# A change to a kernel

A Trainium2 kernel in raw Bass. Each change is traced through the code before it is run; then its result is given, and at the end why.

## The inputs

From the reference program:

~~~python
D_MODEL = 1024
BATCH = 1
SEQ = 128
DEPTH = 2
DEC_BATCH = 1
DEC_SEQ = 256
PAST_LEN = 128
GRID_W = 64
D_CONV = 512
CONV_K = 31
N_HEADS = 8
QK_NOPE = 64
QK_ROPE = 32
QK_DIM = QK_NOPE + QK_ROPE
V_DIM = 64
Q_LORA = 256
KV_LORA = 128
N_GROUPS = 4
EXPERTS_PER_GROUP = 4
N_EXPERTS = N_GROUPS * EXPERTS_PER_GROUP
TOP_K_IN_GROUP = 2
D_EXPERT = 256
ROPE_BASE = 10000.0
Q_BLOCK = 128
EPS = 1e-6
IN_W = 2 * D_CONV + Q_LORA + KV_LORA + QK_ROPE + 2 * D_MODEL
kernel_name = 'hybrid_conv_mla_hmoe_diffusion_step'
~~~

The reference program's inputs, by name, type and shape:

~~~text
x_prompt: float32 [1, 128, 1024]
x_sample: float32 [1, 256, 1024]
cache_ckv: float32 [1, 2, 128, 128]
cache_krope: float32 [1, 2, 128, 32]
c: float32 [1, 1024]
c_ctx: float32 [1024]
w_ada: float32 [2, 1024, 6144]
b_ada: float32 [2, 6144]
norm1: float32 [2, 1024]
w_in: float32 [2, 1024, 3488]
q_lora_norm: float32 [2, 256]
w_uq: float32 [2, 256, 768]
kv_lora_norm: float32 [2, 128]
w_ukv: float32 [2, 128, 1024]
q_norm: float32 [2, 96]
k_norm: float32 [2, 96]
w_o: float32 [2, 512, 1024]
conv_dw: float32 [2, 31, 512]
conv_dw_b: float32 [2, 512]
conv_ln_g: float32 [2, 512]
conv_ln_b: float32 [2, 512]
w_pw2: float32 [2, 512, 1024]
w_out: float32 [2, 1024, 1024]
norm2: float32 [2, 1024]
w_group: float32 [2, 1024, 4]
b_group: float32 [2, 4]
w_expert: float32 [2, 1024, 16]
b_expert: float32 [2, 16]
w1: float32 [2, 16, 1024, 256]
w3: float32 [2, 16, 1024, 256]
w2: float32 [2, 16, 256, 1024]
~~~

## The kernel

This version passes the check below. Parts that the changes do not touch are left out, as marked.

~~~python
from contextlib import ExitStack
import numpy as np
import concourse.bass as bass
from concourse import mybir
F32 = mybir.dt.float32
I32 = mybir.dt.int32
F32R = mybir.dt.float32r
ALU = mybir.AluOpType
ACT = mybir.ActivationFunctionType
AX_X = mybir.AxisListType.X
P = 128
LAYERS = 2
D = 1024
KD = D // P
CTX, LAT, PAST = 128, 256, 128
TOK = CTX + LAT
# ... lines 17 to 20 left out
DC = 512
KC = DC // P
TAPS = 31
HALF = TAPS // 2
H, NOPE, ROPE, VD = 8, 64, 32, 64
# ... lines 26 to 31 stand in the diff
EPS = 1e-6
U_CTX = HALF
U_LAT = HALF + CTX + HALF
U_W = U_LAT + LAT + HALF
Z_W = U_W - 2 * HALF
Z_LAT = CTX + HALF
UNIT = 2048
SLOTS = 6
ADA_UNITS = 6 * D * KD // UNIT
ADA_FIRST = 2 * D * KD // UNIT
ADA_COLS = UNIT // KD
def pre_stream():
# ... lines 44 to 55 stand in the diff
            out += [(name, c), ("next", next(nxt))]
    return out
PRE = pre_stream()
PRE_AT = {e: n for n, e in enumerate(PRE)}
PRE_UNITS = len(PRE)
GROUP_UNITS = 3 * EPG
SPLIT = [e for e in PRE if e[0] in ("lat", "glu", "gate", "wo", "pw2", "wout")]
SPLIT_AT = {e: n for n, e in enumerate(SPLIT)}
PRE_SPLITS = len(SPLIT)
EARLY_SPLITS = SPLIT_AT[("wo", 0)]
PRE_PLACES, MOE_PLACES = 3, 4
# ... lines 67 to 79 left out
C_ID, C_ONE, C_TRI, C_SLOT, C_SEL, C_ROPE, C_ORD, C_ADA = 0, 128, 256, 384, 512, 514, 514 + 64, 514 + 68
# ... lines 81 to 84 left out
EXPERT_STEPS = [("split", 3), ("split", 4), ("places", 0), ("gate", 0), ("split", 5), ("turn", 0), ("split", 6),
                ("gate", 1), ("split", 7), ("split", 8), ("turn", 1), ("split", 9), ("gate", 2), ("split", 10),
                ("turn", 2), ("split", 11), ("gate", 3), ("split", 12), ("turn", 3), ("split", 13), ("gather", 0),
                ("split", 14), ("sum", 0), ("sum", 1), ("gather", 1)]
BACK_BANKS = (6, 4, 0, 1, 7, 5, 6, 4)
# ... lines 90 to 100 stand in the diff
        if bank is None:
            bank = add.next
            add.next = (add.next + 1) % add.banks
        jobs.append((name, index, bank, taker))
    turning = []
    def add_ada(entry):
        if turning:
            add("adaT", turning.pop(), "dve")
        if entry is not None:
            add("ada", entry, "dve")
            turning.append(entry)
    add.next, add.banks = 0, 8
    add("ss", 0, "act")
    for t in range(TT):
        add("lat", t, "dve")
# ... lines 116 to 141 stand in the diff
        if i >= 2:
# ... lines 143 to 151 stand in the diff
    for c in range(4):
        add("oT", c, "dve")
    for name, units, per in (("wo", 2, 4), ("pw2", 2, 4), ("wout", 4, 2)):
# ... lines 155 to 161 stand in the diff
    for j in range(2 * TT):
        add("hrow", j, "dve")
        if j == RANK_AFTER:
# ... lines 165 to 167 left out
JOB = {(n, i): k for k, (n, i, _, _) in enumerate(JOBS)}
FULL_JOBS = [j for j in JOBS if j[0] != "o"]
FULL = {(n, i): k for k, (n, i, _, _) in enumerate(FULL_JOBS)}
# ... lines 171 to 177 left out
def build(nc, wfirst, wpre, wmoe, x0, cond, par_in, const_in, x_out, ckv_out, kr_out):
    ctx = ExitStack()
    with ctx:
        def sem(name):
            return ctx.enter_context(nc.semaphore(name))
# ... lines 183 to 196 left out
        def v3(a, c):
            return a.rearrange("p (c n) -> p c n", c=c)
# ... lines 199 to 206 left out
        mod = v3(place("mod", 48 * 2), 48)
        amp = place("amp", 2 * KD * 2).rearrange("p (w c s) -> p w c s", w=2, c=KD)
        rs = place("rs", Z_W)
# ... lines 210 to 213 left out
        rounds, before = counts[0:1, 0:LAYERS], counts[0:1, LAYERS:2 * LAYERS + 1]
        h_hi = v3(place("h_hi", KD * TOK, F32R), KD)
        h_lo = v3(place("h_lo", KD * TOK, F32R), KD)
# ... lines 217 to 239 left out
        w_hi = [place(f"w_hi{n}", UNIT, F32R, at=att_at + 4 * 2 * UNIT * n) for n in range(PRE_PLACES)]
        w_lo = [place(f"w_lo{n}", UNIT, F32R, at=att_at + 4 * (2 * n + 1) * UNIT) for n in range(PRE_PLACES)]
# ... lines 242 to 305 left out
        ones = const[:, C_ONE:C_ONE + P]
# ... lines 307 to 313 left out
            return par[:, a:b]
        route_w = pf("route_w").rearrange("p (c n) -> p c n", c=KD)
        dw = pf("dw").rearrange("p (c n) -> p c n", c=KC)
# ... lines 317 to 322 stand in the diff
        set_up = sem("set_up")
        settled = sem("settled")
        cond_ready = sem("cond_ready")
# ... lines 326 to 333 left out
        gain2_ready = sem("gain2_ready")
        h_raw = sem("h_raw")
        h_hi_done = sem("h_hi_done")
# ... lines 337 to 344 left out
        layer_set = sem("layer_set")
        psum_full = sem("psum_full")
        taken = {"act": sem("psum_taken_by_act"), "dve": sem("psum_taken_by_dve")}
        sq_ready = sem("sq_ready")
        xn_ready = sem("xn_ready")
        h_ready = sem("h_ready")
# ... lines 351 to 356 left out
        conv_done = sem("conv_done")
# ... lines 358 to 400 left out
        def wait_full(eng, l, name, index=0):
            eng.wait_ge(psum_full, l * len(FULL_JOBS) + (FULL[(name, index)] + 1))
# ... lines 403 to 411 left out
        def make_hi(eng, base, use16, n):
            at = PRE_AT[SPLIT[n]]
            eng.wait_ge(w_landed[pre_slot(at)], use16 + turns_in(at))
            if n >= PRE_PLACES and n < EARLY_SPLITS or n >= EARLY_SPLITS + PRE_PLACES:
                eng.wait_ge(split_used, base + (n - PRE_PLACES + 1))
            nc.scalar.activation(w_hi[n % PRE_PLACES], slot(pre_slot(at)), ACT.Copy).then_inc(split_hi, 1)
        def make_lo(eng, base, n):
            eng.wait_ge(split_hi, base + (n + 1))
            nc.vector.tensor_tensor(w_lo[n % PRE_PLACES], slot(pre_slot(PRE_AT[SPLIT[n]])),
                                    w_hi[n % PRE_PLACES].bitcast(F32), ALU.subtract).then_inc(split_lo, 1)
        def lower(out, whole, leading):
            return nc.vector.tensor_tensor(out, whole, leading.bitcast(F32), ALU.subtract)
        block = ctx.enter_context(nc.Block())
        @block.sync
# ... lines 426 to 436 stand in the diff
                done = rounds_before(sp, l)
                base = splits_before(sp, l, done)
                raw_base = sp.snap(l * n_raw)
                for n, e in enumerate(PRE):
                    if n < SLOTS:
                        sp.wait_ge(raw_used, raw_base + (ADA_FIRST - SLOTS + n + 1))
                        sp.wait_ge(split_lo, base + 1)
                    elif PRE[n - SLOTS] in SPLIT_AT:
                        sp.wait_ge(split_lo, base + (SPLIT_AT[PRE[n - SLOTS]] + 2))
                    else:
                        raw = sum(e not in SPLIT_AT for e in PRE[:n - SLOTS + 1])
                        sp.wait_ge(raw_used, raw_base + (ADA_FIRST + raw))
                    sp.dma_start(slot(pre_slot(n)), wpre[l, n]).then_inc(w_landed[pre_slot(n)], 16)
                def experts(i, g, layers_first=False):
                    split_base = splits_before(sp, l, i)
                    if layers_first:
                        sp.wait_ge(raw_used, raw_base + (ADA_FIRST + n_raw))
                        settle(sp)
                    for m in range(GROUP_UNITS):
                        back = 0 if layers_first and m < SLOTS else m - SLOTS + 1
                        sp.wait_ge(split_lo, split_base + (PRE_SPLITS + back + 1))
                        sp.dma_start(slot(pre_slot(m)), wmoe[l, g, m]).then_inc(w_landed[pre_slot(m)], 16)
# ... lines 459 to 461 left out
                sp.wait_ge(routed, l + 1)
# ... lines 463 to 470 left out
            sp.wait_ge(x_moe, total * KD + 1)
            sp.dma_start(x_out, x[:, :, :]).then_inc(x_stored, 16)
            sp.wait_ge(x_stored, 16)
            sp.wait_ge(ckv_stored, 32 * LAYERS)
        @block.gpsimd
        def _(pool):
            pool.dma_start(par, par_in[0]).then_inc(par_loaded, 16)
            with pool.Fori(0, LAYERS) as l:
                pool.wait_ge(ckv_ready, l + 1)
                pool.dma_start(ckv_out[l], ckvT[:, 0:CTX]).then_inc(ckv_stored, 16)
# ... lines 481 to 485 left out
        def _(pe):
# ... lines 487 to 498 left out
            def product(out, lhs, rhs):
                n = len(lhs)
                for i in range(n):
                    m = mm(out, lhs[i], rhs[i], start=(i == 0), stop=(i == n - 1))
                    if i == 0 and n > 1:
                        first(m)
                return m
            def split_product(out, lhs, rhs, start=True, stop=True):
                n = len(lhs)
                for i, ((lh, ll), (rh, rl)) in enumerate(zip(lhs, rhs)):
                    for j, (a, b) in enumerate(((lh, rh), (lh, rl), (ll, rh))):
                        m = mm(out, a, b, start=(start and i == 0 and j == 0), stop=(stop and i == n - 1 and j == 2))
                        if i == 0 and j == 0:
                            first(m)
                return m
# ... lines 514 to 522 left out
            def ada_columns(out, place):
                for c in range(2):
                    m = mm(out[:, 2 * c:2 * c + 2], ada_rows[:, place, c * P:(c + 1) * P], sel, start=True, stop=True)
# ... lines 526 to 532 stand in the diff
                    pe.wait_ge(w_landed[n % SLOTS], 16 * (n // SLOTS + 1))
                    if n >= 2:
                        pe.wait_ge(ada_taken, n - 1)
                    ada_rows_of(slot(n % SLOTS), ps[:, n % 2, :]).then_inc(ada_full, 1)
                if n:
# ... lines 538 to 540 left out
                    held.append(raw_used)
                    ada_columns(ps[:, 2 + n % 2, :], (n - 1) % 2).then_inc(adaT_full, 1)
            assert not held
            with pe.Fori(0, LAYERS) as l:
# ... lines 545 to 549 left out
                def begin(name, index=0):
                    j = JOB[(name, index)]
                    bank = JOBS[j][2]
                    for n, i, b, _ in reversed(JOBS[:j]):
                        if b == bank:
                            wait_taken(pe, l, n, i)
                            break
                    return ps[:, bank, :]
                def raw_unit(kind, c):
# ... lines 559 to 568 stand in the diff
                def ada(entry):
                    if stage:
                        last = stage.pop()
                        out = begin("adaT", last)
                        wait_taken(pe, l, "ada", last)
                        ada_columns(out, JOB_ADA[last] % 2).then_inc(psum_full, 1)
                    if entry is not None:
                        w = raw_unit(*entry)
                        out = begin("ada", entry)
                        ada_rows_of(w, out).then_inc(psum_full, 1)
                        held.append(raw_used)
                        stage.append(entry)
                def square_sum(which):
                    out = begin("ss", which)
                    for c in range(KD):
                        pe.wait_ge(sq_ready, l * 2 * KD + (which * KD + c + 1))
                        m = mm(out[:, 0:TOK], ones, h[:, c, :], start=(c == 0), stop=(c == KD - 1))
                        if c == 0:
# ... lines 587 to 601 stand in the diff
                    w = split_unit("glu", c, KD)
                    for half, name in enumerate(("glu_a", "glu_b")):
# ... lines 604 to 610 stand in the diff
                        wait_taken(pe, l, "lat", TT - 1)
                    transposes(out, [cq[:, t, c * P:(c + 1) * P] if c < 2 else ckv[:, t, :] for t in range(TT)]
                               ).then_inc(psum_full, 1)
                for c in range(KD):
                    w = split_unit("gate", c, KD)
                    for half in range(2):
# ... lines 617 to 624 stand in the diff
                    t, half = divmod(j, 2)
                    out = begin("q", j)
                    if j == 0:
                        wait_taken(pe, l, "latT", 1)
                    n = H * QK // 2
                    product(out[:, 0:n], [cqT[:, c, t * P:(t + 1) * P] for c in range(2)],
                            [w[:, c * H * QK + half * n:c * H * QK + (half + 1) * n] for c in range(2)]
                            ).then_inc(psum_full, 1)
                held.append(raw_used)
                w = raw_unit("ukv", 0)
                for t in range(KT):
                    for half, name in enumerate(("k", "v")):
                        out = begin(name, t)
                        if t == 0 and half == 0:
                            wait_taken(pe, l, "latT", 2)
# ... lines 640 to 654 stand in the diff
                    if i == 0:
                        wait_taken(pe, l, "kT", H - 1)
                    keys = kT[0:QK, hd, 0:CTX] if t == 0 else kT[0:QK, hd, CTX:KEYS]
                    n = CTX if t == 0 else LAT + PAST
                    product(out[:, 0:n], [qT[0:QK, hd, t * P:(t + 1) * P]], [keys]).then_inc(psum_full, 1)
                def weigh(i):
                    hd, t = divmod(i, TT)
                    n = 1 if t == 0 else KT - 1
                    out = begin("pT", i)
# ... lines 664 to 666 left out
                    m.then_inc(psum_full, 1)
# ... lines 668 to 679 left out
                for i in range(H * TT + 2):
# ... lines 681 to 686 left out
                        last = turned
                    if i == 12:
                        out = begin("var")
# ... lines 690 to 699 stand in the diff
                        wait_taken(pe, l, "o", TT - 1)
                    transposes(out, [o[:, t, c * P:(c + 1) * P] for t in range(TT)]).then_inc(psum_full, 1)
                def widen(name, units, rhs, wait):
                    per = KD // units
                    for n in range(units):
                        w = split_unit(name, n, len(rhs))
                        for c in range(per):
                            out = begin(name, n * per + c)
                            if n + c == 0:
# ... lines 709 to 715 stand in the diff
                ada(None)
# ... lines 717 to 723 stand in the diff
                m.then_inc(psum_full, 1)
                for j in range(2 * TT):
                    t, half = divmod(j, 2)
                    out = begin("hrow", j)
                    transposes(out, [h[:, half * 4 + b, t * P:(t + 1) * P] for b in range(4)]).then_inc(psum_full, 1)
                    if j == RANK_AFTER:
                        out = begin("rank")
                        pe.wait_ge(onehot_ready, l + 1)
                        for t in range(TT + 1):
                            n = min(t + 1, TT)
                            m = product(out[:, t * 4:t * 4 + 4], [tri if j == t else ones for j in range(n)],
                                        [oh_g[:, j, :] for j in range(n)])
                        m.then_inc(psum_full, 1)
# ... lines 737 to 757 left out
                def group_round(i, last):
                    mbase = pe.snap(splits_before(pe, l, i) + PRE_SPLITS)
                    nxt = pe.snap(i + 1)
                    def up(e, half):
# ... lines 762 to 767 left out
                        hi, lo = v3(w_hi[m % MOE_PLACES], 4), v3(w_lo[m % MOE_PLACES], 4)
# ... lines 769 to 782 left out
                    def down(e):
# ... lines 784 to 786 left out
                        hi, lo = v3(w_hi[m % MOE_PLACES], 2), v3(w_lo[m % MOE_PLACES], 2)
# ... lines 788 to 822 left out
                with pe.Fori(0, n) as p:
                    i0 = pe.snap(done + p * GROUPS)
                    pe.wait_ge(x_moe, i0 * KD + 1)
# ... lines 826 to 829 left out
                    group_round(pe.snap(i0 + (GROUPS - 1)), last=True)
        @block.scalar
        def _(act):
            af = nc.scalar.activation
# ... lines 834 to 837 left out
                act.wait_ge(act_order, count[0])
            def rewind():
# ... lines 840 to 852 stand in the diff
                def norm(which):
                    for c in range(KD):
                        if which == 1:
                            wait_taken(act, l, "wout", c)
                        af(h[:, c, :], x[:, c, :], ACT.Square).then_inc(sq_ready, 1)
                    if which == 0:
                        hi(0)
                        hi(1)
                    wait_full(act, l, "ss", which)
                    af(rs[:, 0:TOK], ps_of("ss", which)[:, 0:TOK], ACT.Sqrt, bias=eps[:, 0:1],
                       scale=1.0 / D).then_inc(taken["act"], 1)
# ... lines 864 to 879 stand in the diff
                    wait_full(act, l, "lat", t)
                    src = ps_of("lat", t)
                    for n, (a, b) in enumerate(((0, QL), (QL, QL + KVL), (QL + KVL, QL + KVL + ROPE))):
                        dst = lat_ss[:, n * 3 + t:n * 3 + t + 1] if n < 2 else kr_ss[:, t:t + 1]
                        af(unused[:, t, a:b], src[:, a:b], ACT.Square, accum_out=dst)
                chain(af(unused[:, TT, 0:ROPE], pf("cache_kr"), ACT.Square, accum_out=kr_ss[:, TT:TT + 1]))
                af(lat_r[:, 0:3], lat_ss[:, 0:3], ACT.Sqrt, bias=eps[:, 0:1], scale=1.0 / QL)
                af(lat_r[:, 3:6], lat_ss[:, 3:6], ACT.Sqrt, bias=eps[:, 0:1], scale=1.0 / KVL).then_inc(lat_rms, 1)
                hi(3)
                hi(4)
                for c in range(KC):
# ... lines 891 to 893 left out
                    af(sig[:, c % 2, :], ps_of("glu_b", c)[:, 0:TOK], ACT.Sigmoid).then_inc(taken["act"], 1)
                    hi(5 + c)
                for c in range(2 * KD):
                    wait_full(act, l, "gate", c)
                    af(gates[:, c, :], ps_of("gate", c)[:, 0:TOK], ACT.Sigmoid).then_inc(taken["act"], 1)
# ... lines 899 to 901 left out
                for j in range(2 * TT):
# ... lines 903 to 907 left out
                    af(scratch[:, n_sq % 2, 0:H * QK // 2], src, ACT.Square).then_inc(squared, 1)
# ... lines 909 to 912 left out
                af(head_r[:, 0:24], head_ss[:, 0:24], ACT.Sqrt, bias=eps[:, 1:2], scale=1.0).then_inc(head_rooted, 1)
                for t in range(KT):
# ... lines 915 to 917 left out
                    af(scratch[:, n_sq % 2, :], src, ACT.Square).then_inc(squared, 1)
                    af(k[:, t, :, 0:NOPE], src.rearrange("p (h d) -> p h d", h=H), ACT.Copy).then_inc(taken["act"], 1)
                    n_sq += 1
                    wait_full(act, l, "v", t)
                    af(v[:, t, :], ps_of("v", t), ACT.Copy).then_inc(taken["act"], 1)
                act.wait_ge(head_summed, l * 2 + 2)
                af(head_r[:, 0:32], head_ss[:, 0:32], ACT.Sqrt, bias=eps[:, 0:1], scale=1.0 / QK).then_inc(head_rooted, 1)
                for hd in range(H):
                    wait_full(act, l, "qT", hd)
                    af(qT[0:QK, hd, :], ps_of("qT", hd)[0:QK, 0:TOK], ACT.Copy).then_inc(taken["act"], 1)
                for hd in range(H):
                    wait_full(act, l, "kT", hd)
                    af(kT[0:QK, hd, :], ps_of("kT", hd)[0:QK, :], ACT.Copy).then_inc(taken["act"], 1)
                wait_taken(act, l, "mean")
                af(u[:, :, HALF:HALF + Z_W], z[:, :, :], ACT.Square).then_inc(z_squared, 1)
# ... lines 933 to 940 left out
                def copy_pT(i):
# ... lines 942 to 944 left out
                    af(probsT[:, i % 2, 0:n], ps_of("pT", i)[:, 0:n], ACT.Copy).then_inc(taken["act"], 1)
# ... lines 946 to 956 left out
                for c in range(4):
                    wait_full(act, l, "oT", c)
                    af(oT_hi[:, c, :], ps_of("oT", c)[:, 0:TOK], ACT.Copy).then_inc(oT_hi_done, 1)
# ... lines 960 to 965 left out
                for c in range(KC):
                    af(cT_hi[:, c, 0:CTX], z[:, c, 0:CTX], ACT.Copy)
                    af(cT_hi[:, c, CTX:TOK], z[:, c, Z_LAT:Z_W], ACT.Copy).then_inc(cT_hi_done, 1)
                hi(EARLY_SPLITS + 3)
                hi(EARLY_SPLITS + 4)
                for c in range(KD):
                    act.wait_ge(sum_raw, l * KD + (c + 1))
                    af(h_hi[:, c, :], gates[:, c, :], ACT.Copy).then_inc(sum_hi_done, 1)
# ... lines 974 to 978 left out
                for j in range(2 * TT):
                    t, half = divmod(j, 2)
                    if j == 3:
                        act.wait_ge(ex_in, l + 1)
                        af(ex, ex, ACT.Exp).then_inc(ex_out, 1)
                    wait_full(act, l, "hrow", j)
                    af(hrow_hi[:, t, half * 512:(half + 1) * 512], ps_of("hrow", j), ACT.Copy).then_inc(hrow_hi_done, 1)
# ... lines 986 to 990 left out
                def gathered(i, half):
                    act.wait_ge(hg_full, i * 3 + (half + 1))
                    af(hg_hi[:, 4 * half:4 * half + 4, :], v3(ps[:, 4 + half, :], 4), ACT.Copy).then_inc(hg_hi_done, 1)
                def make_hi_of(i):
                    mbase = act.snap(splits_before(act, l, i) + PRE_SPLITS)
                    m16 = act.snap(landed16(act, l, i) + 16 * (PRE_UNITS // SLOTS))
                    def hi(m):
                        act.wait_ge(w_landed[pre_slot(m)], m16 + turns_in(m))
                        act.wait_ge(split_used, mbase + (m - MOE_PLACES + 1))
                        af(w_hi[m % MOE_PLACES], slot(pre_slot(m)), ACT.Copy).then_inc(split_hi, 1)
                    return hi
                def group_round(i, last):
                    hi = make_hi_of(i)
                    nxt = act.snap(i + 1)
                    def places(_):
                        act.wait_ge(pickT_full, i + 1)
                        af(pickT, ps[:, 6, 0:TOK], ACT.Copy).then_inc(pickT_taken, 1)
                    def silu(e):
# ... lines 1009 to 1011 left out
                        af(hs[:, e % 2, :], ps[:, 2 + e % 2, 0:FE], ACT.Silu).then_inc(silu_done, 1)
                    def hT(e):
# ... lines 1014 to 1016 left out
                        af(hT_hi[:, e % 2, :, :], v3(ps[:, 6 + e % 2, 0:FE], 2), ACT.Copy).then_inc(hT_hi_done, 1)
                    def total(half):
                        act.wait_ge(w2_done, i * EPG + EPG)
                        af(y_hi[:, half * 512:(half + 1) * 512], ps[:, half, :], ACT.Copy).then_inc(y_hi_done, 1)
# ... lines 1021 to 1025 left out
                with act.Fori(0, n) as p:
                    i0 = act.snap(done + p * GROUPS)
                    hi = make_hi_of(i0)
# ... lines 1029 to 1037 left out
        def _(dve):
            vt = nc.vector.tensor_tensor
            vs = nc.vector.tensor_scalar
            stt = nc.vector.scalar_tensor_tensor
# ... lines 1042 to 1052 left out
                dve.sem_clear(dve_order)
                count[0] = 0
            mark(nc.vector.memset(eps[:, 0:1], EPS))
# ... lines 1056 to 1062 stand in the diff
            def add_bias(out, src, bias):
                return vt(out, v3(src, 2), bias.unsqueeze(2).broadcast_to([P, 2, 2]), ALU.add)
            for n in range(ADA_FIRST + 1):
# ... lines 1066 to 1077 left out
            with dve.Fori(0, LAYERS) as l:
# ... lines 1079 to 1085 left out
                gain(0, "norm1").then_inc(layer_set, 1)
                def lo(n):
                    make_lo(dve, base, n)
                stage = []
                def ada(entry):
                    if stage:
                        kind, n = last = stage.pop()
                        wait_full(dve, l, "adaT", last)
                        c = 2 * n
                        out = mod[:, c:c + 2, :] if kind == "ada" else mod_next[:, c:c + 2, :]
                        b0 = c - 16 if kind == "ada" else 32 + c
                        add_bias(out, ps_of("adaT", last)[:, 0:4], pf("b_ada")[:, b0:b0 + 2]).then_inc(taken["dve"], 1)
                    if entry is not None:
                        wait_full(dve, l, "ada", entry)
                        order = JOB_ADA[entry]
                        if order >= 2:
                            wait_full(dve, l, "adaT", ADA_ORDER[order - 2])
                        copy(ada_rows[:, order % 2, :], ps_of("ada", entry)[:, 0:ADA_COLS]).then_inc(taken["dve"], 1)
                        stage.append(entry)
                def norm(which):
# ... lines 1106 to 1118 stand in the diff
                chain(nc.vector.reciprocal(lat_r, lat_r))
                for t in range(TT):
                    src = ps_of("lat", t)
                    vs(cq[:, t, :], src[:, 0:QL], lat_r[:, t:t + 1], None, ALU.mult)
                    vs(ckv[:, t, :], src[:, QL:QL + KVL], lat_r[:, 3 + t:4 + t], None, ALU.mult)
                    copy(kr[:, t, :], src[:, QL + KVL:QL + KVL + ROPE]).then_inc(taken["dve"], 1)
                mark(copy(kr[:, TT, :], pf("cache_kr")))
                lo(3)
                lo(4)
                taps_done = [0] * KC
                last_tap = [0] * KC
                def conv_taps(chunks, n):
                    for _ in range(n):
# ... lines 1132 to 1139 left out
                        else:
                            dve.wait_ge(dve_order, last_tap[c])
                            m = stt(z[:, c, :], src, dw[:, c, tap:tap + 1], z[:, c, :], ALU.mult, ALU.add)
                        taps_done[c] += 1
                        if sum(taps_done) == KC * TAPS:
                            m.then_inc(conv_done, 1)
                        else:
                            last_tap[c] = mark(m)
                for c in range(KC):
                    wait_full(dve, l, "glu_a", c)
                    wait_taken(dve, l, "glu_b", c)
                    src = ps_of("glu_a", c)
# ... lines 1152 to 1159 stand in the diff
                    wait_full(dve, l, "latT", c)
                    part = pf("q_lora")[:, c:c + 1] if c < 2 else pf("kv_lora")
                    dst = cqT[:, c, :] if c < 2 else ckvT[:, 0:TOK]
                    vs(dst, ps_of("latT", c)[:, 0:TOK], part, None, ALU.mult).then_inc(taken["dve"], 1)
                wait_taken(dve, l, "latT", 2)
                nc.vector.memset(most, 0.0).then_inc(ckv_ready, 1)
# ... lines 1166 to 1173 stand in the diff
                    return a.unsqueeze(2).broadcast_to([P, a.shape[1], n])
                def bc_row(a, heads):
                    return a.unsqueeze(1).broadcast_to([P, heads, a.shape[1]])
                def rotate(rows, tile):
                    part = rows[:, :, NOPE:QK].rearrange("p h (a s f) -> p h a s f", a=2, s=2)
# ... lines 1179 to 1182 left out
                    vt(tmp[0], x1, cos, ALU.mult)
# ... lines 1184 to 1211 left out
                vt(hs4, hs4, kr_ss.unsqueeze(2).broadcast_to([P, KT, H]), ALU.add).then_inc(head_summed, 1)
# ... lines 1213 to 1231 left out
                wait_full(dve, l, "mean")
# ... lines 1233 to 1246 left out
                for i in range(H * TT + 2):
# ... lines 1248 to 1251 left out
                    if i == 14:
                        wait_taken(dve, l, "var")
                        chain(nc.vector.reciprocal(rs[:, :], rs[:, :]))
# ... lines 1255 to 1263 stand in the diff
                    vt(o[:, t, :].rearrange("p (h d) -> p h d", h=H), ps[:, 5 + t, :].rearrange("p (h d) -> p h d", h=H),
                       bc_head(row_sum[:, t * H:(t + 1) * H], VD), ALU.mult).then_inc(taken["dve"], 1)
                lo(EARLY_SPLITS)
                dve.wait_ge(ckv_stored, l * 32 + 32)
                for c in range(4):
                    dve.wait_ge(oT_hi_done, l * 4 + (c + 1))
                    lower(oT_lo[:, c, :], ps_of("oT", c)[:, 0:TOK], oT_hi[:, c, :]).then_inc(taken["dve"], 1)
                lo(EARLY_SPLITS + 1)
                lo(EARLY_SPLITS + 2)
                for c in range(KC):
                    dve.wait_ge(cT_hi_done, l * KC + (c + 1))
                    lower(cT_lo[:, c, 0:CTX], z[:, c, 0:CTX], cT_hi[:, c, 0:CTX])
                    m = lower(cT_lo[:, c, CTX:TOK], z[:, c, Z_LAT:Z_W], cT_hi[:, c, CTX:TOK])
                m.then_inc(conv_act, 1)
                splits = iter(range(EARLY_SPLITS + 3, PRE_SPLITS))
                for c in range(KD):
                    wait_full(dve, l, "wo", c)
                    vt(gates[:, KD + c, :], gates[:, KD + c, :], ps_of("wo", c)[:, 0:TOK], ALU.mult
# ... lines 1282 to 1288 stand in the diff
                for c in range(KD):
                    wait_full(dve, l, "pw2", c)
                    vt(gates[:, c, :], gates[:, c, :], ps_of("pw2", c)[:, 0:TOK], ALU.mult).then_inc(taken["dve"], 1)
                    wait_taken(dve, l, "pw2", c)
                    vt(gates[:, c, :], gates[:, c, :], gates[:, KD + c, :], ALU.add).then_inc(sum_raw, 1)
                    if c:
                        finish_sum(c - 1)
                    if c % 4 == 3:
# ... lines 1297 to 1303 stand in the diff
                        m = stt(x[:, c, a:b], ps_of("wout", c)[:, a:b], mod[:, 16 + c, st:st + 1], x[:, c, a:b],
                                ALU.mult, ALU.add)
                    m.then_inc(taken["dve"], 1)
                    if c % 2:
# ... lines 1308 to 1315 stand in the diff
                    return a.unsqueeze(2).broadcast_to([P, TT, 4])
                def one_hot(dst, src, m):
                    chain(vt(tie, src, b4(m), ALU.is_ge))
                    chain(stt(tie, tie, -8.0, order4.unsqueeze(1).broadcast_to([P, TT, 4]), ALU.mult, ALU.add))
                    chain(nc.vector.tensor_reduce(low, tie, AX_X, ALU.min))
                    return vt(dst, tie, b4(low), ALU.is_equal)
                wait_full(dve, l, "logit")
                vt(lg, ps_of("logit")[:, 0:TT * NR].rearrange("p (t n) -> p t n", t=TT),
# ... lines 1324 to 1341 left out
                vt(ex[:, :, 4], m2, m1, ALU.subtract).then_inc(ex_in, 1)
                chain(one_hot(oh_2, e_rest, m2))
                def rows_lo(js):
                    for j in js:
# ... lines 1346 to 1348 left out
                        lower(hrow_lo[:, t, a:b], ps_of("hrow", j), hrow_hi[:, t, a:b]).then_inc(taken["dve"], 1)
# ... lines 1350 to 1388 left out
                def make_lo_of(i):
                    mbase = dve.snap(splits_before(dve, l, i) + PRE_SPLITS)
                    def lo(m):
                        dve.wait_ge(split_hi, mbase + (m + 1))
                        lower(w_lo[m % MOE_PLACES], slot(pre_slot(m)), w_hi[m % MOE_PLACES]).then_inc(split_lo, 1)
                    return lo
                def group_round(i, g, last):
                    lo = make_lo_of(i)
                    nxt = dve.snap(i + 1)
                    def gated(e):
# ... lines 1399 to 1403 left out
                        stt(hm[:, e % 2, :], hs[:, e % 2, :], cwg[:, e:e + 1], ps[:, 2 + e % 2, FE:2 * FE],
                            ALU.mult, ALU.mult).then_inc(hm_ready, 1)
# ... lines 1406 to 1413 left out
                    def total(half):
                        dve.wait_ge(y_hi_done, i * 2 + (half + 1))
                        a, b = half * 512, (half + 1) * 512
                        lower(y_lo[:, a:b], ps[:, half, :], y_hi[:, a:b]).then_inc(y_dve, 1)
# ... lines 1418 to 1431 left out
                with dve.Fori(0, n) as p:
                    i0 = dve.snap(done + p * GROUPS)
                    make_pick(0)
                    lo = make_lo_of(i0)
# ... lines 1436 to 1440 left out
                    with dve.Fori(0, GROUPS - 1) as g:
                        group_round(dve.snap(i0 + g), g, last=False)
                    group_round(dve.snap(i0 + (GROUPS - 1)), None, last=True)
                    chain(vs(pos, pos, -float(P), None, ALU.add))
                    rewind()
def _fold(w, cols):
    kk, n = w.shape
    return w.reshape(kk // P, P, n // cols, cols).transpose(2, 1, 0, 3).reshape(n // cols, P, kk // P * cols)
def _unit(a):
    out = np.zeros((P, UNIT), np.float32)
    out[:, :a.shape[1]] = a
# ... lines 1452 to 1464 stand in the diff
    return np.stack([by[kind][n] for kind, n in PRE])
def _moe_units(w, l):
    w13 = np.concatenate([w["w1"][l], w["w3"][l]], axis=2)
    up = w13.reshape(EXPERTS, 2, 4, P, 2 * FE).transpose(0, 1, 3, 2, 4).reshape(EXPERTS, 2, P, UNIT)
    down = w["w2"][l].reshape(EXPERTS, 2, P, D).transpose(0, 2, 1, 3).reshape(EXPERTS, P, UNIT)
    return np.stack([np.stack([up[g * EPG + e, half] if kind == "up" else down[g * EPG + e] for kind, e, half in GROUP])
                     for g in range(GROUPS)])
def _columns(a):
    return a.reshape(-1, P).T
# ... lines 1474 to 1487 left out
    return np.concatenate([parts[n] for n, _ in _FIELDS], axis=1)
# ... lines 1489 to 1525 left out
~~~

## The check

Each version is built for the chip and then run in the instruction-level simulator with its race detector on. The run must end, and the outputs must be finite and agree with the reference within bounds. A version can fail by a data race, a semaphore race, a deadlock, NaN or inf, wrong values, a read of memory that it has not written, or a refusal by the build. The simulator fills memory that was never written with NaN and refuses most reads of bytes that still belong to an earlier tile.

## Change 1, to the kernel above

~~~diff
--- before.py
+++ after.py
@@ -26,6 +26,7 @@
 QK = NOPE + ROPE
 NF = ROPE // 4
 QL, KVL = 256, 128
+LAT_W = QL + KVL + ROPE
 GROUPS, EPG = 4, 4
 EXPERTS = GROUPS * EPG
 FE = 256
@@ -44,12 +45,10 @@
     ada = iter(range(ADA_FIRST, ADA_UNITS))
     out = [("lat", 0), ("lat", 1)]
     for c in range(KC):
-        out += [("glu", c), ("ada", next(ada))]
+        out += [("glu", c), ("ada", next(ada)), ("ada", next(ada))]
     for c in range(KD):
-        out.append(("gate", c))
-        if c < KD - 2:
-            out.append(("ada", next(ada)))
-    out += [("uq", 0), ("ukv", 0)] + [("ada", n) for n in ada]
+        out += [("gate", c), ("ada", next(ada))]
+    out += [("uq", 0), ("ukv", 0)]
     nxt = iter(range(ADA_FIRST))
     for name, n in (("wo", 2), ("pw2", 2), ("wout", 4)):
         for c in range(n):
@@ -90,11 +89,14 @@
 def group_steps(last):
     return [(kind, n) for kind, n in EXPERT_STEPS
             if not (last and (kind == "gather" or kind == "split" and n >= GROUP_UNITS))]
-def ada_after(kind, c):
+def adas_after(kind, c):
     n = PRE_AT[(kind, c)] + 1
-    return PRE[n] if n < PRE_UNITS and PRE[n][0] in ("ada", "next") else None
+    out = []
+    while n < PRE_UNITS and PRE[n][0] in ("ada", "next"):
+        out.append(PRE[n])
+        n += 1
+    return out
 RANK_AFTER = 2
-ADA_AT = {1 + 4 * n: e for n, e in enumerate(PRE[PRE_AT[("ukv", 0)] + 1:PRE_AT[("wo", 0)]])}
 def pre_jobs():
     jobs = []
     def add(name, index, taker, bank=None):
@@ -116,26 +118,27 @@
     for c in range(KC):
         add("glu_a", c, "dve")
         add("glu_b", c, "act")
-        add_ada(ada_after("glu", c))
+        for e in adas_after("glu", c):
+            add_ada(e)
     for c in range(3):
         add("latT", c, "dve")
     for c in range(KD):
         add("gate", 2 * c, "act")
         add("gate", 2 * c + 1, "act")
-        if c < KD - 2:
-            add_ada(ada_after("gate", c))
+        for e in adas_after("gate", c):
+            add_ada(e)
     add_ada(None)
     for j in range(2 * TT):
         add("q", j, "act")
     for t in range(KT):
         add("k", t, "act")
         add("v", t, "act")
+    add("mean", 0, "dve")
     for h in range(H):
         add("qT", h, "act")
     for h in range(H):
         add("kT", h, "act")
     add.next, add.banks = 0, 5
-    add("mean", 0, "dve")
     for i in range(H * TT + 2):
         if i < H * TT:
             add("s", i, "act")
@@ -143,9 +146,6 @@
             add("pT", i - 2, "dve" if i % 2 == 0 else "act")
         if i == 12:
             add("var", 0, "act")
-        if i in ADA_AT:
-            add_ada(ADA_AT[i])
-    add_ada(None)
     for t in range(TT):
         add("o", t, "dve", 5 + t)
     add.next, add.banks = 0, 8
@@ -155,7 +155,8 @@
         for n in range(units):
             for c in range(per):
                 add(name, n * per + c, "dve")
-            add_ada(ada_after(name, n))
+            for e in adas_after(name, n):
+                add_ada(e)
     add_ada(None)
     add("ss", 1, "act")
     add("logit", 0, "dve")
@@ -317,6 +318,7 @@
         def slot(s, n=1):
             return ring[:, s * UNIT:(s + n) * UNIT]
         loaded = sem("loaded")
+        x_loaded = sem("x_loaded")
         par_loaded = sem("par_loaded")
         w_landed = [sem(f"w_landed{s}") for s in range(SLOTS)]
         raw_used = sem("raw_used")
@@ -426,11 +428,12 @@
         def _(sp):
             sp.dma_start(cond_sb[:, :, :], cond).then_inc(loaded, 16)
             sp.dma_start(const[:, :], const_in).then_inc(loaded, 16)
-            sp.dma_start(x[:, :, :], x0).then_inc(loaded, 16)
             for n in range(ADA_FIRST):
                 if n >= SLOTS:
                     sp.wait_ge(raw_used, n - SLOTS + 1)
                 sp.dma_start(slot(n % SLOTS), wfirst[n]).then_inc(w_landed[n % SLOTS], 16)
+                if n == 3:
+                    sp.dma_start(x[:, :, :], x0).then_inc(x_loaded, 16)
             sp.wait_ge(set_up, 1)
             n_raw = PRE_UNITS - PRE_SPLITS
             with sp.Fori(0, LAYERS) as l:
@@ -526,7 +529,7 @@
                     if c == 0:
                         first(m)
                 return m
-            pe.wait_ge(loaded, 48)
+            pe.wait_ge(loaded, 32)
             pe.wait_ge(condp_ready, 1)
             for n in range(ADA_FIRST + 1):
                 if n < ADA_FIRST:
@@ -559,10 +562,11 @@
                     at = PRE_AT[(kind, c)]
                     pe.wait_ge(w_landed[pre_slot(at)], base16 + turns_in(at))
                     return slot(pre_slot(at))
-                def split_unit(kind, c, chunks):
+                def split_unit(kind, c, chunks, width=None):
                     n = SPLIT_AT[(kind, c)]
                     wait_made(pe, base, n)
-                    hi, lo = v3(w_hi[n % PRE_PLACES], chunks), v3(w_lo[n % PRE_PLACES], chunks)
+                    used = chunks * width if width else UNIT
+                    hi, lo = (v3(a[n % PRE_PLACES][:, 0:used], chunks) for a in (w_hi, w_lo))
                     return lambda a, b: [(hi[:, d, a:b], lo[:, d, a:b]) for d in range(chunks)]
                 def pairs(hi, lo, chunks, a, b):
                     return [(hi[:, d, a:b], lo[:, d, a:b]) for d in range(chunks)]
@@ -587,15 +591,13 @@
                             first(m)
                     m.then_inc(psum_full, 1)
                 square_sum(0)
-                wq = split_unit("lat", 0, KD)
-                wk = split_unit("lat", 1, KD)
+                lat = split_unit("lat", 0, 4, LAT_W)(0, LAT_W) + split_unit("lat", 1, 4, LAT_W)(0, LAT_W)
                 for t in range(TT):
                     out = begin("lat", t)
                     if t == 0:
                         pe.wait_ge(h_ready, l * KD + KD)
                     rows = pairs(h_hi, h_lo, KD, t * P, (t + 1) * P)
-                    split_product(out[:, 0:QL], rows, wq(0, QL))
-                    split_product(out[:, QL:QL + KVL + ROPE], rows, wk(0, KVL + ROPE)).then_inc(psum_full, 1)
+                    split_product(out[:, 0:LAT_W], rows, lat).then_inc(psum_full, 1)
                 held.extend([split_used, split_used])
                 tokens = pairs(h_hi, h_lo, KD, 0, TOK)
                 for c in range(KC):
@@ -604,7 +606,8 @@
                         out = begin(name, c)
                         split_product(out[:, 0:TOK], w(half * P, (half + 1) * P), tokens).then_inc(psum_full, 1)
                     held.append(split_used)
-                    ada(ada_after("glu", c))
+                    for e in adas_after("glu", c):
+                        ada(e)
                 for c in range(3):
                     out = begin("latT", c)
                     if c == 0:
@@ -617,8 +620,8 @@
                         out = begin("gate", 2 * c + half)
                         split_product(out[:, 0:TOK], w(half * P, (half + 1) * P), tokens).then_inc(psum_full, 1)
                     held.append(split_used)
-                    if c < KD - 2:
-                        ada(ada_after("gate", c))
+                    for e in adas_after("gate", c):
+                        ada(e)
                 ada(None)
                 w = raw_unit("uq", 0)
                 for j in range(2 * TT):
@@ -640,15 +643,15 @@
                         product(out[:, 0:512], [ckvT[:, t * P:(t + 1) * P]], [w[:, half * 512:(half + 1) * 512]]
                                 ).then_inc(psum_full, 1)
                 held.append(raw_used)
+                out = begin("mean")
+                pe.wait_ge(conv_done, l + 1)
+                product(out[:, 0:Z_W], [ones] * KC, [z[:, c, :] for c in range(KC)]).then_inc(psum_full, 1)
                 for n, (name, tiles) in enumerate((("qT", TT), ("kT", KT))):
                     pe.wait_ge(qk_ready, l * 2 + (n + 1))
                     for hd in range(H):
                         out = begin(name, hd)
                         transposes(out[0:QK, :], [q[:, t, hd, :] if n == 0 else k[:, t, hd, :] for t in range(tiles)]
                                    ).then_inc(psum_full, 1)
-                out = begin("mean")
-                pe.wait_ge(conv_done, l + 1)
-                product(out[:, 0:Z_W], [ones] * KC, [z[:, c, :] for c in range(KC)]).then_inc(psum_full, 1)
                 def scores(i):
                     hd, t = divmod(i, TT)
                     out = begin("s", i)
@@ -690,10 +693,7 @@
                         pe.wait_ge(z_squared, l + 1)
                         product(out[:, 0:Z_W], [ones] * KC, [u[:, c, HALF:HALF + Z_W] for c in range(KC)]
                                 ).then_inc(psum_full, 1)
-                    if i in ADA_AT:
-                        ada(ADA_AT[i])
                 attend(H * TT - 1, *last)
-                ada(None)
                 for c in range(4):
                     out = begin("oT", c)
                     if c == 0:
@@ -709,7 +709,8 @@
                                 wait()
                             split_product(out[:, 0:TOK], w(c * P, (c + 1) * P), rhs).then_inc(psum_full, 1)
                         held.append(split_used)
-                        ada(ada_after(name, n))
+                        for e in adas_after(name, n):
+                            ada(e)
                 widen("wo", 2, pairs(oT_hi, oT_lo, 4, 0, TOK), lambda: wait_taken(pe, l, "oT", 3))
                 widen("pw2", 2, pairs(cT_hi, cT_lo, KC, 0, TOK), lambda: pe.wait_ge(conv_act, l + 1))
                 widen("wout", 4, pairs(h_hi, h_lo, KD, 0, TOK), lambda: pe.wait_ge(merged, l * KD + KD))
@@ -717,7 +718,7 @@
                 square_sum(1)
                 out = begin("logit")
                 for c in range(KD):
-                    pe.wait_ge(h_raw, l * 2 * KD + (KD + c + 1))
+                    pe.wait_ge(h_raw, l * KD + (c + 1))
                     for t in range(TT):
                         m = mm(out[:, t * NR:(t + 1) * NR], h[:, c, t * P:(t + 1) * P], route_w[:, c, :],
                                start=(c + t == 0), stop=(c == KD - 1 and t == TT - 1))
@@ -840,13 +841,14 @@
                 if count[0]:
                     act.sem_clear(act_order)
                     count[0] = 0
-            act.wait_ge(loaded, 48)
+            act.wait_ge(loaded, 32)
             af(cond_sb[:, :, :], cond_sb[:, :, :], ACT.Silu).then_inc(cond_ready, 1)
             act.wait_ge(set_up, 1)
             with act.Fori(0, LAYERS) as l:
                 done = rounds_before(act, l)
                 base = splits_before(act, l, done)
                 base16 = landed16(act, l, done)
+                act.wait_ge(x_loaded, 16)
                 act.wait_ge(x_moe, done * KD + 1)
                 def hi(n):
                     make_hi(act, base, base16, n)
@@ -864,16 +866,10 @@
                     act.wait_ge(gain2_ready if which else layer_set, l + 1)
                     for c in range(KD):
                         act.wait_ge(xn_ready, l * 2 * KD + (which * KD + c + 1))
+                        out, done_sem = (h, h_raw) if which else (h_hi, h_hi_done)
                         for st, (a, b) in enumerate(((0, CTX), (CTX, TOK))):
-                            m = af(h[:, c, a:b], h[:, c, a:b], ACT.Identity, scale=amp[:, which, c, st:st + 1],
-                                   bias=mod[:, 24 * which + c, st:st + 1])
-                        m.then_inc(h_raw, 1)
-                        if which == 0 and c:
-                            act.wait_ge(h_raw, l * 2 * KD + c)
-                            af(h_hi[:, c - 1, :], h[:, c - 1, :], ACT.Copy).then_inc(h_hi_done, 1)
-                    if which == 0:
-                        act.wait_ge(h_raw, l * 2 * KD + KD)
-                        af(h_hi[:, KD - 1, :], h[:, KD - 1, :], ACT.Copy).then_inc(h_hi_done, 1)
+                            m = af(out[:, c, a:b], h[:, c, a:b], ACT.Identity, bias=mod[:, 24 * which + c, st:st + 1])
+                        m.then_inc(done_sem, 1)
                 norm(0)
                 hi(2)
                 for t in range(TT):
@@ -1056,7 +1052,7 @@
             mark(nc.vector.memset(eps[:, 1:2], EPS * QK))
             chain(nc.vector.memset(condp[:, :, :], 0.0))
             nc.vector.memset(before, 0).then_inc(set_up, 1)
-            dve.wait_ge(loaded, 48)
+            dve.wait_ge(loaded, 32)
             dve.wait_ge(cond_ready, 1)
             copy(condp[:, :, 0:2], cond_sb[:, :, :]).then_inc(condp_ready, 1)
             rewind()
@@ -1106,13 +1102,20 @@
                     wait_taken(dve, l, "ss", which)
                     chain(nc.vector.reciprocal(rs[:, 0:TOK], rs[:, 0:TOK]))
                     for c in range(KD):
-                        vt(h[:, c, :], x[:, c, :], rs[:, 0:TOK], ALU.mult).then_inc(xn_ready, 1)
+                        for st, (a, b) in enumerate(((0, CTX), (CTX, TOK))):
+                            m = stt(h[:, c, a:b], x[:, c, a:b], amp[:, which, c, st:st + 1], rs[:, a:b],
+                                    ALU.mult, ALU.mult)
+                        m.then_inc(xn_ready, 1)
                 lo(0)
                 lo(1)
+                dve.wait_ge(layer_set, l + 1)
                 norm(0)
                 for c in range(KD):
                     dve.wait_ge(h_hi_done, l * KD + (c + 1))
-                    lower(h_lo[:, c, :], h[:, c, :], h_hi[:, c, :]).then_inc(h_ready, 1)
+                    for st, (a, b) in enumerate(((0, CTX), (CTX, TOK))):
+                        m = stt(h_lo[:, c, a:b], h[:, c, a:b], mod[:, c, st:st + 1],
+                                h_hi[:, c, a:b].bitcast(F32), ALU.add, ALU.subtract)
+                    m.then_inc(h_ready, 1)
                 chain(nc.vector.memset(u[:, :, :], 0.0))
                 lo(2)
                 dve.wait_ge(lat_rms, l + 1)
@@ -1152,8 +1155,9 @@
                     vt(u[:, c, U_CTX:U_CTX + CTX], src[:, 0:CTX], sig[:, c % 2, 0:CTX], ALU.mult)
                     vt(u[:, c, U_LAT:U_LAT + LAT], src[:, CTX:TOK], sig[:, c % 2, CTX:TOK], ALU.mult
                        ).then_inc(taken["dve"], 1)
+                    for e in adas_after("glu", c):
+                        ada(e)
                     lo(5 + c)
-                    ada(ada_after("glu", c))
                     conv_taps(c + 1, CONV_GLU[c])
                 copy(ckvT[:, TOK:KEYS], pf("cache_ckv"))
                 for c in range(3):
@@ -1166,8 +1170,8 @@
                 for c in range(KD):
                     if 9 + c < EARLY_SPLITS:
                         lo(9 + c)
-                    if c < KD - 2:
-                        ada(ada_after("gate", c))
+                    for e in adas_after("gate", c):
+                        ada(e)
                     conv_taps(KC, (KC * TAPS - CONV_EARLY + KD - 1) // KD)
                 ada(None)
                 def bc_head(a, n):
@@ -1255,9 +1259,6 @@
                         for c in range(KC):
                             m = vt(z[:, c, :], z[:, c, :], rs[:, :], ALU.mult)
                         m.then_inc(z_normed, 1)
-                    if i in ADA_AT:
-                        ada(ADA_AT[i])
-                ada(None)
                 dve.wait_ge(pv_done, l * H * TT + H * TT)
                 chain(nc.vector.reciprocal(row_sum, row_sum))
                 for t in range(TT):
@@ -1282,7 +1283,8 @@
                        ).then_inc(taken["dve"], 1)
                     if c % 4 == 3:
                         lo(next(splits))
-                        ada(ada_after("wo", c // 4))
+                        for e in adas_after("wo", c // 4):
+                            ada(e)
                 def finish_sum(c):
                     dve.wait_ge(sum_hi_done, l * KD + (c + 1))
                     lower(h_lo[:, c, :], gates[:, c, :], h_hi[:, c, :]).then_inc(merged, 1)
@@ -1297,7 +1299,8 @@
                         if c == KD - 1:
                             finish_sum(c)
                         lo(next(splits))
-                        ada(ada_after("pw2", c // 4))
+                        for e in adas_after("pw2", c // 4):
+                            ada(e)
                 for c in range(KD):
                     wait_full(dve, l, "wout", c)
                     for st, (a, b) in enumerate(((0, CTX), (CTX, TOK))):
@@ -1308,8 +1311,10 @@
                         for n in splits:
                             lo(n)
                             break
-                        ada(ada_after("wout", c // 2))
+                        for e in adas_after("wout", c // 2):
+                            ada(e)
                 gain(1, "norm2").then_inc(gain2_ready, 1)
+                dve.wait_ge(gain2_ready, l + 1)
                 ada(None)
                 norm(1)
                 def b4(a):
@@ -1452,13 +1457,12 @@
     return out[None]
 def _pre_units(w, l):
     w_in = w["w_in"][l]
-    i0, i1, i3 = 2 * DC, 2 * DC + QL, 2 * DC + QL + KVL + ROPE
+    i0, i3 = 2 * DC, 2 * DC + LAT_W
     glu = w_in[:, :i0].reshape(D, 2, KC, P).transpose(0, 2, 1, 3).reshape(D, i0)
-    latent = np.zeros((D, 256), np.float32)
-    latent[:, :i3 - i1] = w_in[:, i1:i3]
+    latent = _fold(w_in[:, i0:i3], LAT_W).reshape(P, 2, 4 * LAT_W)
     ukv = w["w_ukv"][l].reshape(KVL, H, NOPE + VD)
     ukv = np.concatenate([ukv[:, :, :NOPE].reshape(KVL, -1), ukv[:, :, NOPE:].reshape(KVL, -1)], axis=1)
-    by = {"lat": np.concatenate([_fold(w_in[:, i0:i1], 256), _fold(latent, 256)]), "glu": _fold(glu, 256),
+    by = {"lat": np.concatenate([_unit(latent[:, n]) for n in range(2)]), "glu": _fold(glu, 256),
           "gate": _fold(w_in[:, i3:], 256), "uq": _unit(_fold(w["w_uq"][l], H * QK)[0]), "ukv": _unit(ukv),
           "pw2": _fold(w["w_pw2"][l], 512), "wo": _fold(w["w_o"][l], 512), "wout": _fold(w["w_out"][l], 256),
           "ada": _fold(w["w_ada"][l], ADA_COLS), "next": _fold(w["w_ada"][(l + 1) % LAYERS], ADA_COLS)}
~~~

### Trace

1. Diff in order.
 - `LAT_W` is 416.
 - `pre_stream` puts two ada units after each glu and one after each gate, none after ukv.
 - `ada_after` becomes the list `adas_after`, and `ADA_AT` goes.
 - `pre_jobs` moves "mean" before qT and drops the adas in attention.
 - Semaphore `x_loaded` is new; the x DMA follows `wfirst[3]`; `loaded` waits fall to 32.
 - PE: `split_unit` takes a width, lat is one 416-column product, mean is issued before the transposes, and the `h_raw` wait is `l * KD + (c + 1)`.
 - ACT: norm 0 writes `h_hi` directly, norm 1 writes `h`, and `amp` is no longer read.
 - DVE: `stt` applies `amp`; `h_lo` comes from `h`, `mod` and `h_hi`; waits on `layer_set` and `gain2_ready` are added; `lo(5 + c)` follows the adas.
 - Host: the lat units are packed anew.

2. Unit counts. ADA_UNITS = 24 and ADA_FIRST = 8, so the iterator holds 16. glu takes 8 and gate takes 8, so `next(ada)` never runs dry. PRE stays 48: 18 + 8 + 4 split or plain entries by name (lat 2, glu 4, gate 8, uq, ukv, wo 2, pw2 2, wout 4 = 24), 16 ada, 8 next. Divisible by SLOTS as before.

3. Lat packing. `_fold(w_in[:, i0:i3], LAT_W)` gives [1, 128, 3328], reshaped to [128, 2, 1664]. K-chunks 0..3 lie in half 0 and 4..7 in half 1. `_unit` pads to 2048 and returns `out[None]`, so the concatenation is [2, 128, 2048]. PE takes `[:, 0:1664]` as four chunks of 416 from each unit, eight pairs against eight of `rows`. Column order q, kv, rope matches ACT's slices. i3 is 1440, as before. The output is 416 fp32, inside one 2 KiB bank. Both units are awaited, since `split_unit` calls `wait_made` for each.

4. Can the glu loop deadlock? Positions: lat 0,1; glu0 2; ada8,9 at 3,4; glu1 5; ada10,11 at 6,7; glu2 8; ada12,13 at 9,10; glu3 11; ada14,15 at 12,13; gate0 14; gate1 16; gate2 18.
 - c=0: `hi(5)` needs position 11, behind positions 9 and 10, which need raw 3 and 4 used. Raw 4 is released by a later PE matmul, at the latest glu1's. glu1 needs `lo(3)`, done before the loop, and bank 1, held by lat0, already taken. It proceeds.
 - c=1: `hi(6)` needs position 14, so raw 7 (ada11) used. PE reaches ada11 through adaT10, which waits for DVE to take ada10. If `lo(6)` stood before the adas, that would be a cycle. The diff places `ada(e)` before `lo(5 + c)`, so DVE takes ada10 and ada11 first. glu2 then releases raw 7; its bank 7 (job 15) waits for adaT8, taken at c=0.
 - c=2: position 16 needs raw 10, released at glu3, whose split 5 was made at c=0; job 21 waits for job 13, adaT10, taken at c=1.
 - c=3: position 18 needs raw 12, released by adaT14.

5. The gate loop keeps `lo(9 + c)` before the adas. c=0: position 20 needs raw 13, released by gate0 at the latest, and `lo(6)`. `hi(9)` needs gate0 used, released when adaT15 is issued, and ada15 was taken at glu c=3. c=1: position 22 is behind 21, raw 15 (ada16), released by gate1's first matmul; DVE took ada16 at c=0. c=4, the last: position 28 is behind 27, raw 21, the unit of gate 3, same shape. ACT's `hi` calls here are in left-out lines.

6. Do the three ada orders agree? Jobs: adaT(previous), ada(e), per entry. PE and DVE `ada` follow the same order, with one pending in `stage` across latT. From `order` 2 on, each `ada_rows` parity is reused only after `wait_full(... ADA_ORDER[order - 2])`. `JOB_ADA` itself is left out. `ada(None)` remains after the gates on all sides, and both removed in attention go together.

7. Mean moved. Jobs before it: 1 + 3 + 8 + 3 + 16 + 32 + 6 + 8 = 77, bank 5. `begin` waits for job 69, k0, taken by ACT. qT7 lands in bank 5 and waits for DVE to take mean. Could DVE be stuck? It reaches `wait_full(dve, l, "mean")` after its q and k work, which needs q, k, v full, all issued by PE before mean, and ACT's roots, which precede the qT copies. PE waits on `conv_done`; the taps end in DVE's gate loop, since eight calls of ceil((124 − CONV_EARLY)/8) cover the rest. No cycle. DVE's taken order is unchanged, since every job between is ACT's. kT7 follows in bank 5, so the `o` banks are last held by ACT jobs as before.
 The raw mark of uq can ride on mean's `first(m)`, n = 4; the carrier's own code is left out.

8. x load. Two DMAs give `loaded` exactly 32, and all three printed waits ask for 32. ACT waits `x_loaded` 16 before its first Square of x. DVE's first read of x follows `wait_taken(dve, l, "ss", which)`, signalled after ACT's Square, so it is ordered. The DMA is issued at n=3, before the first `raw_used` wait at n=6.

9. Norm arithmetic. DVE forms x·amp·rs in `h`; ACT writes h + shift to `h_hi`; DVE forms (h + shift) − h_hi. That equals the old pair. All operands are SBUF; the scalar is a [P,1] pointer, legal for VectorE. For which = 1 ACT shifts `h` in place, and `h_raw` now rises KD per layer, matching PE's wait. `h_hi_done` still rises KD per layer.

10. Is `amp` stale? The Trainium skill's VectorE page warns that program order alone does not make a same-engine read of a [P,1] scalar safe. `dve.wait_ge(layer_set, l + 1)` and `dve.wait_ge(gain2_ready, l + 1)` follow the gain writes and close it. The `mod` shift is read after the same wait, as ACT reads it.

11. Overwrites of `h`. DVE writes `h` only after ss is taken, so PE has read the squares. The later read of `h` for `h_lo` precedes ACT's norm 1 Square, which waits for wout to be taken by DVE, later in its order. `h_hi` of layer 1 follows `x_moe`.

12. Weighing: no printed line yields a fault. The riskiest access is DVE reading `amp` as a scalar, closed by the `layer_set` and `gain2_ready` waits; the riskiest ordering is the doubled ada stream, closed by `lo(5 + c)` after the adas. Residual risk lies in left-out `hi` placement and `held` handling. The forecast is a pass.

Verdict before the run: it passes the check (chance of passing: 84 in 100).

### Result

The version passed the check.

## Why change 1 passed

A near version deadlocked:

~~~text
DeadlockException: Deadlock detected!
simulate(): machine quiescent with 14 timeline(s) still parked — deadlock:
  Core 0: PE waits for DVE, DVE waits for ACT, ACT waits for SP, SP waits for PE.
  The program has branches, so an instruction said to be still to come may never run.
  Core 0: PE is stuck at I-1221 (Matmult, kernel.py:528): psum_taken_by_dve (Sem135) is 4 and must be >= 5. DVE I-5509 (TensorCopy, kernel.py:1127) adds 1 on each pass of its loop, and DVE is stuck in that loop at I-5538; 109 more instructions would add to it.
[cut]
~~~

From that version to this one:

~~~diff
--- before.py
+++ after.py
@@ -1156,7 +1156,7 @@
                     vt(u[:, c, U_LAT:U_LAT + LAT], src[:, CTX:TOK], sig[:, c % 2, CTX:TOK], ALU.mult
                        ).then_inc(taken["dve"], 1)
-                    lo(5 + c)
                     for e in adas_after("glu", c):
                         ada(e)
+                    lo(5 + c)
                     conv_taps(c + 1, CONV_GLU[c])
                 copy(ckvT[:, TOK:KEYS], pf("cache_ckv"))
~~~

The riskiest place is the first trip of DVE's glu loop. `PRE` now puts two ada units behind each glu unit: ada 8 and 9 at positions 3 and 4, glu3 (split 5) at 11. `lo(5)` waits for ACT's `hi(5)`, which waits for position 11. SP loads in order, and position 9 reuses ada 8's slot, so it waits for `raw_used` of ADA_FIRST + 1. That increment is in `held` and rides on PE's next product, the adaT of ada 8. Before it, PE does `wait_taken(pe, l, "ada", last)`.

With `lo(5 + c)` first, this closes a cycle. DVE has taken lat three times and glu_a 0 once, which is the message's 4; the copy of ada 8 would be the 5th. The message names the cycle PE, DVE, ACT, SP; it does not name the source line of I-5538, which is likely `lo(5)`.

With `ada(e)` first, DVE takes ada 8, the adaT of ada 8, and ada 9. PE's adaT product then releases raw 1, and glu1's first matmul releases raw 2 (ada 9) at the latest. Position 11 can load, and `lo(5)` completes. The rule comes from the code's own waits and the message.

On a chip. No chip run of this version is shown, and a pass in the simulator leaves that open.

The trace in hindsight. Step 4 decided it, naming `lo(5 + c)` after the adas. It tested the opposite order only at c=1; the near version already stops at c=0.

Step 2, "18 + 8 + 4": 22 split and 2 plain entries, then 16 ada and 8 next, give 48.

Steps 4 and 5 are not wrong in their raw numbers: there "raw n" names the unit at position n of `PRE`, as "raw 7 (ada11)" shows, while this section counts increments of `raw_used` past ADA_FIRST. In step 4, raw 3, 4, 7, 10 and 12 are increments 1, 2, 4, 6 and 7.

In step 5, raw 13, 15 and 21 are increments 8, 9 and 12.

The release points named fit these units. ACT's `hi` calls in the gate loop and the carrier of `held` on mean rested on left-out lines. The run settles the deadlock doubts for the simulator.

To carry over. When more units are put into a shared in-order ring, recheck every wait for a later unit: the consumer must first take the results that let the earlier slots be freed, starting with the loop's first trip.
